# A change to a kernel

A Trainium2 kernel in Tile. Each change is traced through the code before it is run; then its result is given, and at the end why.

## The inputs

From the reference program:

~~~python
D_MODEL = 1024
BATCH = 1
SEQ = 1024
DEPTH = 1
DEC_BATCH = 1
DEC_SEQ = 32
PAST_LEN = 2048
CHUNK = 64
QBLK = 128
PE_DIM = 256
DA_HEADS = 4
DA_HD = 64
DA_VD = 2 * DA_HD
RT_HEADS = 4
RT_KD = 128
RT_VD = 128
D_FF = 2816
CONV_W = 3
N_BUCKETS = 32
MAX_DIST = 128
EPS = 1e-6
ROPE_BASE = 10000.0
DA_Q = DA_HEADS * 2 * DA_HD
DA_K = DA_HEADS * 2 * DA_HD
DA_V = DA_HEADS * DA_VD
RT_Q = RT_HEADS * RT_KD
RT_K = RT_HEADS * RT_KD
RT_V = RT_HEADS * RT_VD
RT_G = RT_HEADS * RT_VD
IN_WIDTHS = (DA_Q, DA_K, DA_V, RT_Q, RT_K, RT_V, RT_G, D_MODEL, D_MODEL)
D_IN = DA_Q + DA_K + DA_V + RT_Q + RT_K + RT_V + RT_G + 2 * D_MODEL
kernel_name = "diffattn_retention_parallel_streaming_encoder"
_first_inputs = setup_inputs
_narrow_inputs = setup_inputs
~~~

The reference program's inputs, by name, type and shape:

~~~text
x_prompt: float32 [1, 1024, 1024]
x_sample: float32 [1, 32, 1024]
p_prompt: float32 [1, 1, 1024, 256]
p_sample: float32 [1, 1, 32, 256]
cache_k: float32 [1, 1, 2048, 4, 128]
cache_v: float32 [1, 1, 2048, 4, 128]
state_ret: float32 [1, 1, 4, 128, 128]
state_conv: float32 [1, 1, 2, 2816]
rel_bias: float32 [32, 4]
g_mix: float32 [1, 1024]
w_in: float32 [1, 1024, 5632]
g_q: float32 [1, 64]
g_k: float32 [1, 64]
lam_q1: float32 [1, 64]
lam_k1: float32 [1, 64]
lam_q2: float32 [1, 64]
lam_k2: float32 [1, 64]
g_da: float32 [1, 128]
g_rt: float32 [1, 128]
w_bd: float32 [1, 512, 1024]
w_br: float32 [1, 512, 1024]
w_o: float32 [1, 1024, 1024]
g_ffn: float32 [1, 1024]
w_g: float32 [1, 1024, 2816]
w_u: float32 [1, 1024, 2816]
conv_w: float32 [1, 3, 2816]
conv_b: float32 [1, 2816]
w_d: float32 [1, 2816, 1024]
g_pe: float32 [1, 1024]
w_pe: float32 [1, 256, 1024]
w_pg: float32 [1, 1024, 1024]
~~~

## The kernel

This version passes the check below. Parts that the changes do not touch are left out, as marked.

~~~python
from contextlib import ExitStack
import numpy as np
import concourse.bass as bass
import concourse.tile as tile
from concourse import mybir
from concourse._compat import with_exitstack
F32 = mybir.dt.float32
F32R = mybir.dt.float32r
I32 = mybir.dt.int32
AF = mybir.ActivationFunctionType
ALU = mybir.AluOpType
AX = mybir.AxisListType
SEQ, DEC, D, PAST, FF, PED = 1024, 32, 1024, 2048, 2816, 256
T = SEQ + DEC
H = 4
KD = D // 128
NT = SEQ // 128
NF = FF // 128
NKT = PAST // 128
HT = T // 2
SC = HT // 2
CW = 352
CHUNKS = [(i * CW, CW) for i in range(T // CW)]
EPS = 1e-6
LAM0 = 0.2
MAGIC = 1597463007.0
C_RM, C_F, C_V, C_MASK, C_J, C_JS = 0, 512, 576, 590, 846, 974
C_ID = C_JS + 64
NC_CONST = C_ID + 128
def _gamma(h):
    return 1.0 - 2.0 ** (-5.0 - h)
def _constants():
    c = np.zeros((128, NC_CONST), np.float64)
    i = np.arange(128)
    j = np.arange(256)
    c[:, C_MASK:C_MASK + 256] = np.where((i[:, None] < 64) & (j[None, :] >= 192), -1e30, 0.0)
    c[127 - i, C_J + i] = 1.0
    c[i, C_ID + i] = 1.0
    for m in range(2):
        q = np.arange(32)
        c[127 - q, C_JS + m * 32 + q] = 1.0
    scale = 128.0 ** -0.5
    for h in range(H):
        g = _gamma(h)
        c[:, C_RM + h * 128:C_RM + (h + 1) * 128] = np.where(
            i[None, :] >= i[:, None], g ** (-(i[:, None] + 1.0)) * scale, 0.0)
        c[:, C_V + h] = g ** (i + 1.0)
# ... lines 48 to 60 left out
    large = 8 + (np.log(nf / np.float32(8)) / np.float32(np.log(16.0)) * np.float32(8)).astype(np.int32)
    bucket = np.where(rel > 0, 16, 0) + np.where(n < 8, n, np.minimum(large, 15))
    hot = np.zeros((32, 384), np.float32)
    hot[bucket, np.arange(383)] += 1.0
    hot[15, :383] -= 1.0
    return c.astype(np.float32), rot.astype(np.float32), hot
@with_exitstack
def layer_kernel(ctx: ExitStack, tc: tile.TileContext, I, O):
    nc = tc.nc
    V, S, PE, G = nc.vector, nc.scalar, nc.tensor, nc.gpsimd
    def pool(name, bufs=1, stack=ctx, **kw):
        return stack.enter_context(tc.tile_pool(name=name, bufs=bufs, **kw))
    dram = pool("scratch", space=bass.MemoryType.DRAM)
    const = pool("const")
    wp = pool("wp")
    mp = pool("mp")
    sp = pool("sp")
    ap_ = pool("act")
    pg = pool("pg", bufs=3, space=bass.MemoryType.PSUM)
    ps_ = pool("ps", bufs=3, space=bass.MemoryType.PSUM)
    pm = pool("pm", bufs=2, space=bass.MemoryType.PSUM)
    d_xT = dram.tile([KD * 128, T], F32, name="d_xT")
    d_od = dram.tile([H * 128, T], F32, name="d_od")
    d_or = dram.tile([H * 128, T], F32, name="d_or")
    d_gt = dram.tile([2 * KD * 128, T], F32, name="d_gt")
    d_h = dram.tile([KD * 128, T], F32, name="d_h")
    d_pp = dram.tile([KD * 128, T], F32, name="d_pp")
    d_s = dram.tile([NF * 128, T], F32, name="d_s")
    d_vs = dram.tile([DEC, H * 128], F32, name="d_vs")
    d_b = dram.tile([H, 384], F32, name="d_b")
    def load(out, in_):
        nc.sync.dma_start(out=out, in_=in_)
    def store(out, in_):
        G.dma_start(out=out, in_=in_)
    def gt(n=512):
        return pg.tile([128, 512], F32, name="gt", tag="g")[:, :n]
    def st(n=512):
        return ps_.tile([128, 512], F32, name="st", tag="s")[:, :n]
    def mt(n=512):
        return pm.tile([128, 512], F32, name="mt", tag="m")[:, :n]
    def mtile(n=512, dt=F32):
        return mp.tile([128, n], dt, name="mtile", tag="M", bufs=3)
    def etile():
        return mp.tile([128, CW], F32, name="etile", tag="E", bufs=3)
    def small(n, name="sm", bufs=6):
        return sp.tile([128, n], F32, name=name, tag=f"{name}{n}", bufs=bufs)
    def copy(out, in_):
        return S.activation(out, in_, AF.Copy)
    def after(ins, other):
        tc.add_manual_dep(ins.ins, other.ins.name,
                          mybir.DependencyInfo(mybir.DependencyClass.NoSync, mybir.DependencyReason.DATA),
                          reason="order")
        return ins
    def rsqrt_steps(y, ss, n, scale, eps=EPS):
        v = small(n, "rsv", 2)
        t = small(n, "rst", 2)
        V.tensor_scalar(out=v, in0=ss, scalar1=scale, scalar2=eps, op0=ALU.mult, op1=ALU.add)
        yield
        V.tensor_scalar(out=y.bitcast(I32), in0=v.bitcast(I32), scalar1=-0.5, scalar2=MAGIC,
                        op0=ALU.mult, op1=ALU.add)
        yield
        for _ in range(3):
# ... lines 123 to 127 left out
            yield
    def rsqrt(y, ss, n, scale, eps=EPS):
        for _ in rsqrt_steps(y, ss, n, scale, eps):
            pass
    ident = const.tile([128, 128], F32, name="ident")
# ... lines 133 to 135 left out
    ones = const.tile([128, 1], F32, name="ones")
    V.memset(ones, 1.0)
    convw = const.tile([128, 110], F32, name="convw")
    cvec = const.tile([128, 49], F32, name="cvec")
    convb = cvec[:, 0:22]
    gffn, gpe = cvec[:, 30:38], cvec[:, 38:46]
    gmix = const.tile([128, 8], F32, name="gmix")
    gda = const.tile([128, 3], F32, name="gda")
# ... lines 144 to 147 left out
    def vectors():
# ... lines 149 to 151 left out
        S.dma_start(out=vraw[0:22, 128:256], in_=I["conv_b"].rearrange("o (f p) -> (o f) p", p=128))
        for n, nm in enumerate(("g_mix", "g_ffn", "g_pe")):
            S.dma_start(out=vraw[22 + 8 * n:30 + 8 * n, 128:256], in_=I[nm].rearrange("o (f p) -> (o f) p", p=128))
        S.dma_start(out=vraw[46:47, 128:256], in_=I["g_da"])
        S.dma_start(out=vraw[47:48, 128:256], in_=I["g_rt"])
# ... lines 157 to 163 left out
        V.tensor_scalar(out=gda[:, 0:1], in0=cvec[:, 46:47], scalar1=1.0 - LAM0, scalar2=None, op0=ALU.mult)
        V.tensor_scalar(out=gda[:, 1:2], in0=cvec[:, 47:48], scalar1=0.5, scalar2=None, op0=ALU.mult)
        V.tensor_scalar(out=gda[:, 2:3], in0=cvec[:, 48:49], scalar1=0.125, scalar2=None, op0=ALU.mult)
    def load_w(pieces, width=1024):
        raw = wp.tile([128, 1024], F32, name="wraw", tag="raw", bufs=2)
        for o, w, src in pieces:
            if len(src.shape) == 3:
                k = src.shape[1]
                load(raw[:, 0:width].rearrange("p (k c) -> p k c", k=k)[:, :, o:o + w], src)
            else:
                load(raw[:, o:o + w], src)
        return raw
    def split_w(pieces, width=1024):
        raw = pieces if not isinstance(pieces, list) else load_w(pieces, width)
        parts = []
        for c in range(0, width, 512):
            hi = wp.tile([128, 512], F32R, name="whi", tag="hi", bufs=6)
            lo = wp.tile([128, 512], F32R, name="wlo", tag="lo", bufs=6)
            r = raw[:, c:c + 512]
            S.activation(hi, r, AF.Copy)
            V.tensor_tensor(out=lo, in0=r, in1=hi.bitcast(F32), op=ALU.subtract)
            parts.append((hi, lo))
        return lambda c0, n: tuple(x[:, c0 % 512:c0 % 512 + n] for x in parts[c0 // 512])
    def w_unit(w, cols, kt=KD, late_split=False):
        halves = []
        for h0 in range(0, kt, 4):
            pcs, o = [], 0
            for c0, wd in cols:
                pcs.append((o, wd, w[h0 * 128:(h0 + 4) * 128, c0:c0 + wd].rearrange("(k p) c -> p k c", p=128)))
                o += wd
            halves.append(load_w(pcs) if late_split else split_w(pcs))
        if late_split:
            return halves
        return w_get(halves)
    def w_get(halves):
        return lambda k: halves[k // 4]((k % 4) * 256, 256)
    def mm3(ps, ws, xs, first=True, last=True):
        n = len(ws)
        for i in range(n):
            (wh, wl), (xh, xl) = ws[i], xs[i]
            PE.matmul(ps, wh, xh, start=first and i == 0, stop=False)
            PE.matmul(ps, wh, xl, start=False, stop=False)
            PE.matmul(ps, wl, xh, start=False, stop=last and i == n - 1)
    def split_x(hi, lo, src, scale=None):
        if scale is None:
            S.activation(hi, src, AF.Copy)
            V.tensor_tensor(out=lo, in0=src, in1=hi.bitcast(F32), op=ALU.subtract)
        else:
            S.activation(hi, src, AF.Copy, scale=scale)
            V.scalar_tensor_tensor(out=lo, in0=src, scalar=scale, in1=hi.bitcast(F32),
                                   op0=ALU.mult, op1=ALU.subtract)
    def fm(get, j, xs, c0, n):
        ps = gt(n)
        ks = range(len(xs))
        mm3(ps, [tuple(a[:, j * 128:(j + 1) * 128] for a in get(k)) for k in ks],
            [tuple(a[:, c0:c0 + n] for a in xs[k]) for k in ks])
        return ps
    def act_pair(pl, tag, bufs):
        return tuple(pl.tile([128, T], F32R, name="apair", tag=tag, bufs=bufs) for _ in range(2))
    def bcast_rows(dst, r):
        for b0 in range(0, T, 512):
            n = min(512, T - b0)
            ps = mt()
            for o in range(0, n, 128):
                k = min(128, n - o)
                t = (b0 + o) // 128
                PE.matmul(ps[:, o:o + k], r[0:k, t:t + 1].to_broadcast([k, 128]), ident[0:k, 0:k],
                          start=True, stop=True)
            V.tensor_copy(dst[:, b0:b0 + n], ps[:, :n])
    rstd_b = const.tile([128, T], F32, name="rstd_b")
    w_in = I["w_in"][0]
    A = [act_pair(ap_, "A", 16) for _ in range(KD)]
    def gate_unit(u):
        get = w_unit(w_in, [(3584 + u * 256, 256)])
        for j in range(2):
            for c0, n in CHUNKS:
                ps = fm(get, j, A, c0, n)
                z = etile()
                V.tensor_tensor(out=z[:, :n], in0=ps, in1=rstd_b[:, c0:c0 + n], op=ALU.mult)
                S.activation(z[:, :n], z[:, :n], AF.Tanh, scale=0.5)
                r0 = (u * 2 + j) * 128
                store(d_gt[r0:r0 + 128, c0:c0 + n], z[:, :n])
    with ExitStack() as p1s:
        p1 = pool("p1", stack=p1s)
        def ftile(dt=F32):
            return p1.tile([128, T], dt, name="ft", tag="F", bufs=6)
        def ztile():
            return p1.tile([128, 8, 128], F32, name="zt", tag="Z", bufs=3)
        def vtile():
            return p1.tile([128, 8, 128], F32, name="vt", tag="V", bufs=3)
        def ptile(dt=F32):
            return p1.tile([128, 1024], dt, name="pt", tag="P", bufs=3)
        def otile():
            return p1.tile([128, 8, 128], F32, name="ot", tag="O", bufs=1)
        asam = p1.tile([128, KD, 64], F32R, name="asam")
        ssx = const.tile([128, 9], F32, name="ssx")
        V.memset(ssx, 1.0)
        rstd = const.tile([128, 9], F32, name="rstd")
        def tok(t):
            return 128 if t < 8 else 32
        def qk_weights(h, late_split=False):
            return w_unit(w_in, [(h * 128, 128), (512 + h * 128, 128)], late_split=late_split)
# ... lines 266 to 274 left out
        def step():
            if steps:
                next(steps.pop(0)[0], None)
# ... lines 278 to 330 left out
        cst = p1.tile([128, C_MASK], F32, name="cst")
        cosr = p1.tile([128, T], F32, name="cosr")
        sinr = p1.tile([128, T], F32, name="sinr")
        def rotary_tables():
            load(cst, I["c_cst"][:, 0:C_MASK])
            for i in range(2):
                load(cosr[64 * i:64 * i + 64, :], I["c_rot"][0:64, :])
                load(sinr[64 * i:64 * i + 64, :], I["c_rot"][64:128, :])
            bcast_rows(rstd_b, rstd)
            V.tensor_tensor(out=cosr, in0=cosr, in1=rstd_b, op=ALU.mult)
            V.tensor_tensor(out=sinr[0:64, :], in0=sinr[0:64, :], in1=rstd_b[0:64, :], op=ALU.mult)
            V.scalar_tensor_tensor(out=sinr[64:128, :], in0=sinr[64:128, :], scalar=-1.0, in1=rstd_b[64:128, :],
                                   op0=ALU.mult, op1=ALU.mult)
            V.scalar_tensor_tensor(out=sgn, in0=cst[:, C_V + 13:C_V + 14], scalar=nlam,
                                   in1=cst[:, C_V + 12:C_V + 13], op0=ALU.mult, op1=ALU.add)
        gk = p1.tile([128, 64], F32, name="gk")
        S.dma_start(out=gk, in_=I["g_k"].to_broadcast([128, 64]))
        lam2 = p1.tile([128, 2], F32, name="lam2")
        nlam = p1.tile([128, 1], F32, name="nlam")
        sgn = p1.tile([128, 1], F32, name="sgn")
        rb = p1.tile([32, 4], F32, name="rb")
        bias = p1.tile([128, H, 256], F32, name="bias")
        bias_s = p1.tile([128, 2, 160], F32, name="bias_s")
# ... lines 354 to 382 left out
        qs = p1.tile([128, H, 128], F32R, name="qs")
# ... lines 384 to 386 left out
        ks_h = p1.tile([128, H, 32], F32R, name="ks_h")
        ks_l = p1.tile([128, H, 32], F32R, name="ks_l")
        vrs = p1.tile([32, H, 128], F32, name="vrs")
        def tok_unit(get, evac):
            for t in range(9):
                n = 128 if t < 8 else 32
# ... lines 393 to 408 left out
        def qk_unit(h):
            z = [ztile(), ztile()]
            zs = p1.tile([32, 2, 128], F32, name="zs", tag="zs", bufs=1)
            def evac(t, ps):
                if t < 8:
                    for i in range(2):
                        S.activation(z[i][:, t, :], ps[:, i * 128:i * 128 + 128], AF.Copy, scale=rstd[:, t:t + 1])
                else:
                    S.activation(zs, ps.rearrange("p (a b) -> p a b", a=2), AF.Copy, scale=rstd[0:32, 8:9])
# ... lines 418 to 483 left out
            def evac(t, ps):
                if t < 8:
                    for i in range(2):
                        S.activation(v2[i][:, t, :], ps[:, i * 128:i * 128 + 128], AF.Copy, scale=rstd[:, t:t + 1])
                else:
                    dst = vrs[:, 2 * hp:2 * hp + 2, :].rearrange("p a b -> p (a b)") if not outs else ps
                    V.tensor_scalar(out=dst, in0=ps, scalar1=rstd[0:32, 8:9], scalar2=None, op0=ALU.mult)
                    if outs:
                        store(O["v_sample"][0, 0, :, 2 * hp:2 * hp + 2, :].rearrange("p h d -> p (h d)"), ps)
                        store(d_vs[:, hp * 256:hp * 256 + 256], ps)
# ... lines 494 to 498 left out
        def out_ss(n):
            ss = small(n, "ssn", 2)
            V.memset(ss, 1.0)
            return ss
        def out_evac(dst, src, ss, scale=1.0):
            S.activation(dst, src, AF.Square, scale=scale, accum_out=ss)
            S.activation(dst, src, AF.Copy, scale=scale)
        def head_norm(o3, ss, n):
            np_ = o3.shape[0]
            r = small(n, "rn", 2)
            rsqrt(r, ss, n, 1.0 / 128)
            V.tensor_tensor(out=o3, in0=o3, in1=r[0:np_, :].unsqueeze(2).to_broadcast([np_, n, 128]), op=ALU.mult)
# ... lines 511 to 673 left out
        def gr_unit(hp):
            get = w_unit(w_in, [(3072 + hp * 256, 256)])
            for j in range(2):
                g = ftile()
                for c0, n in CHUNKS:
                    ps = fm(get, j, A, c0, n)
                    z, t = etile(), etile()
                    V.tensor_tensor(out=z[:, :n], in0=ps, in1=rstd_b[:, c0:c0 + n], op=ALU.mult)
                    S.activation(t[:, :n], z[:, :n], AF.Tanh, scale=0.5)
                    V.scalar_tensor_tensor(out=g[:, c0:c0 + n], in0=t[:, :n], scalar=1.0, in1=z[:, :n],
                                           op0=ALU.add, op1=ALU.mult)
                sgr[2 * hp + j] = g
        def ret(h):
            q, k = qkr.pop(h)
            v = vts.pop(h)
            g = sgr.pop(h)
            gam = _gamma(h)
            gq = cst[:, C_V + h:C_V + h + 1]
# ... lines 692 to 695 left out
            os_ = p1.tile([32, 1, 128], F32, name="os_", tag="os_", bufs=1)
# ... lines 697 to 716 left out
            for b in range(2):
# ... lines 718 to 722 left out
                V.tensor_tensor(out=at.rearrange("p (a b) -> p a b", a=4), in0=ps.rearrange("p (a b) -> p a b", a=4),
                                in1=rm.unsqueeze(1).to_broadcast([128, 4, 128]), op=ALU.mult)
                po = mt()
                for i in range(4):
# ... lines 727 to 751 left out
            rsqrt(orr, oss, 9, 1.0 / 128)
            V.tensor_tensor(out=o, in0=o, in1=orr[:, 0:8].unsqueeze(2).to_broadcast([128, 8, 128]), op=ALU.mult)
            V.tensor_scalar(out=os_[:, 0, :], in0=os_[:, 0, :], scalar1=orr[0:32, 8:9], scalar2=None, op0=ALU.mult)
            for b in range(3):
# ... lines 756 to 778 left out
        att(1)
        qk_prep(2)
        v_unit(1024, 1, True)
        gate_unit(1)
        qk_unit(3)
        att(2)
        gate_unit(2)
        gate_unit(3)
        qk_prep(3)
        att(3)
        gate_unit(4)
        gr_unit(0)
        att_sample(0)
        v_unit(2560, 0, False)
        qkr_unit(0)
        ret(0)
        qkr_unit(2)
        qkr_unit(1)
        ret(1)
        att_sample(1)
        v_unit(2560, 1, False)
        gr_unit(1)
        ret(2)
        qkr_unit(3)
        ret(3)
        gate_unit(5)
        gate_unit(6)
    lp = pool("late")
    def xtile(dt=F32):
        return lp.tile([128, T], dt, name="lx", tag="X", bufs=13)
    def ytile(n=T, dt=F32):
        return lp.tile([128, n], dt, name="ly", tag="Y", bufs=6, padded_shape=[128, 1060])
    def snap():
        return lp.tile([128, SC], F32, name="snap", tag="S", bufs=8)
    on = [0]
    def o_tile():
        on[0] += 1
        return xtile(F32R) if on[0] <= 13 else ytile(dt=F32R)
    outs = {}
    for nm, src in (("d", d_od), ("r", d_or)):
        for h in range(H):
            hi, lo = o_tile(), o_tile()
            raw = ytile()
            load(raw, src[h * 128:(h + 1) * 128, :])
            split_x(hi, lo, raw)
            outs[nm, h] = (hi, lo)
    for u in range(7, 8):
        gate_unit(u)
    xd = [outs["d", h] for h in range(H)]
    xr = [outs["r", h] for h in range(H)]
    mix = [[ap_.tile([128, 2, HT], F32R, name="mix", tag="A", bufs=16) for _ in range(2)] for _ in range(KD)]
    for u in range(4):
        gd = w_unit(I["w_bd"][0], [(u * 256, 256)], 4)
        gr = w_unit(I["w_br"][0], [(u * 256, 256)], 4)
        for j in range(2):
            m = u * 2 + j
            td, tr = ytile(), ytile()
            load(td, d_gt[m * 128:(m + 1) * 128, :])
            load(tr, d_gt[(KD + m) * 128:(KD + m + 1) * 128, :])
            for c0, n in CHUNKS:
                cs = slice(c0, c0 + n)
                pd = fm(gd, j, xd, c0, n)
                pr = fm(gr, j, xr, c0, n)
                t1, t2 = etile(), etile()
                V.scalar_tensor_tensor(out=t1[:, :n], in0=td[:, cs], scalar=1.0, in1=pd, op0=ALU.add, op1=ALU.mult)
                V.scalar_tensor_tensor(out=t2[:, :n], in0=tr[:, cs], scalar=1.0, in1=pr, op0=ALU.add, op1=ALU.mult)
                V.tensor_tensor(out=t1[:, :n], in0=t1[:, :n], in1=t2[:, :n], op=ALU.add)
                for a, e in ((c0, min(c0 + n, HT)), (max(c0, HT), c0 + n)):
                    if a < e:
                        mt_, o = mix[m][a // HT], a // HT * HT
                        split_x(mt_[:, 0, a - o:e - o], mt_[:, 1, a - o:e - o], t1[:, a - c0:e - c0])
    def sq_add(acc, src, m):
        if acc is None:
            acc = ytile()
            S.activation(acc, src, AF.Square)
            return acc
        sq = ytile()
        for c0, n in CHUNKS if m == KD - 1 else [(0, T)]:
            cs = slice(c0, c0 + n)
            S.activation(sq[:, cs], src[:, cs], AF.Square)
            (V if m >= KD - 2 else G).tensor_tensor(out=acc[:, cs], in0=acc[:, cs], in1=sq[:, cs], op=ALU.add)
        return acc
    def rms_rows(acc):
        ps = mt(16)
        ss = small(9, "ss9", 1)
        V.memset(ss, 1.0)
        for t in range(9):
            n = 128 if t < 8 else 32
            PE.matmul(ps[0:n, t:t + 1], acc[:, t * 128:t * 128 + n], ones, start=True, stop=True)
        V.tensor_copy(ss[:, 0:8], ps[:, 0:8])
        V.tensor_copy(ss[0:32, 8:9], ps[0:32, 8:9])
        r = small(9, "r9", 1)
        rsqrt(r, ss, 9, 1.0 / D)
        rb_ = ytile()
        for b0, pt in ((0, mt()), (512, st()), (1024, st())):
            n = min(512, T - b0)
            for o in range(0, n, 128):
                k = min(128, n - o)
                t = (b0 + o) // 128
                PE.matmul(pt[:, o:o + k], r[0:k, t:t + 1].to_broadcast([k, 128]), ident[0:k, 0:k],
                          start=True, stop=True)
            if b0 == 512:
                copy(rb_[:, b0:b0 + n], pt)
            else:
                V.tensor_copy(rb_[:, b0:b0 + n], pt[:, :n])
        return rb_
    seq_last = [None]
    def seq(ins):
        if seq_last[0] is not None:
            after(ins, seq_last[0])
        seq_last[0] = ins
    ORDER = ("b11", "b21", "t2", "t1", "t3", "t4", "b22")
    KH = KD // 2
    ops = {nm: [] for nm in ORDER}
    def build(items):
        todo = []
        def low():
            t, src, scale = todo.pop(0)
            if scale is None:
                seq(V.tensor_tensor(out=t[:, 1, :], in0=src, in1=t[:, 0, :].bitcast(F32), op=ALU.subtract))
            else:
                seq(V.scalar_tensor_tensor(out=t[:, 1, :], in0=src, scalar=scale, in1=t[:, 0, :].bitcast(F32),
                                           op0=ALU.mult, op1=ALU.subtract))
        for nm, prep, src, scale in items:
            if prep is not None:
                seq(prep())
            if nm is None:
                continue
            pl, tag, bufs = (ap_, "A", 16) if ORDER.index(nm) < 4 else (lp, "X", 13)
            t = pl.tile([128, 2, HT], F32R, name="op" + nm, tag=tag, bufs=bufs)
            S.activation(t[:, 0, :], src, AF.Copy, scale=1.0 if scale is None else scale)
            ops[nm].append(t)
            todo.append((t, src, scale))
            if len(todo) > 2:
                low()
# ... lines 914 to 916 left out
    def normed(b, k, kk, c):
        def f():
            return V.scalar_tensor_tensor(out=b[k], in0=b[k], scalar=gffn[:, kk:kk + 1], in1=rb1[:, c:c + HT],
                                          op0=ALU.mult, op1=ALU.mult)
        return f
    def summed(out, in0, in1, op):
        return lambda: V.tensor_tensor(out=out, in0=in0, in1=in1, op=op)
    hx = [xtile() for _ in range(KD)]
    b11, b12 = ([f[:, c:c + HT] for f in hx[0:KH]] for c in (0, HT))
    b21, b22 = ([f[:, c:c + HT] for f in hx[KH:KD]] for c in (0, HT))
    kept = None
    def rms_half(t0, facc):
        nonlocal rb1
        ps = mt(16)
        ss = small(5, "ss5", 2)
        V.memset(ss, 1.0)
        for t in range(5):
            n = 128 if t < 4 else HT - 512
# ... lines 935 to 950 left out
    for hf in range(2):
        t0 = hf * HT
        facc = None
        for i, u in enumerate(range(4) if hf == 0 else range(3, -1, -1)):
# ... lines 955 to 959 left out
            for j in range(2):
# ... lines 961 to 965 left out
                for c0 in (0, SC):
                    ps = fm(get, j, xs, c0, SC)
                    V.scalar_tensor_tensor(out=hm[:, c0:c0 + SC], in0=ps, scalar=0.5, in1=xT[:, c0:c0 + SC],
                                           op0=ALU.mult, op1=ALU.add)
                store(d_h[m * 128:(m + 1) * 128, t0:t0 + HT], hm)
                if facc is None:
                    facc = ytile()[:, 0:HT]
                    S.activation(facc, hm, AF.Square)
                else:
                    sq = ytile()[:, 0:HT]
                    cs = [(0, HT)] if i < 3 or j == 0 else [(0, SC), (SC, HT)]
                    for a, e in cs:
                        S.activation(sq[:, a:e], hm[:, a:e], AF.Square)
                        V.tensor_tensor(out=facc[:, a:e], in0=facc[:, a:e], in1=sq[:, a:e], op=ALU.add)
            if hf == 0 and i == 1:
                pT = [tuple(xtile(F32R) for _ in range(2)) for _ in range(2)]
                for b in range(3):
                    w = 512 if b < 2 else 32
                    pr = ytile()[:, 0:1024].rearrange("p (a c) -> p a c", a=4)
                    if b < 2:
                        load(pr, I["p_prompt"][0, 0, b * 512:(b + 1) * 512, :].rearrange("(a p) c -> p a c", p=128))
                    else:
                        load(pr[0:32, 0, :], I["p_sample"][0, 0])
                    for k in range(2):
                        ps = st()
                        for c in range(0, w, 128):
                            n = min(128, w)
                            PE.transpose(ps[:, c:c + n], pr[0:n, c // 128, k * 128:(k + 1) * 128], ident[0:n, 0:n])
                        split_x(pT[k][0][:, b * 512:b * 512 + w], pT[k][1][:, b * 512:b * 512 + w], ps[:, :w])
            if hf == 1 and i == 0:
                rms_half(0, first)
            elif hf == 1 and i < 3:
                build([("b11", normed(b11, k, k, 0), b11[k], None) for k in range(KH)] if i == 1 else
                      [("b21", normed(b21, k, k + KH, 0), b21[k], None) for k in range(KH)])
        first = first if hf else facc
    rms_half(HT, facc)
    for u in range(4):
        get = w_get([split_w([(0, 256, I["w_pe"][0, :, u * 256:u * 256 + 256].rearrange("(k p) c -> p k c", p=128))],
                             width=512)])
        for j in range(2):
            m = u * 2 + j
            for c0, n in CHUNKS:
                ps = fm(get, j, pT, c0, n)
                z = etile()
                copy(z[:, :n], ps)
                load(d_pp[m * 128:(m + 1) * 128, c0:c0 + n], z[:, :n])
    t1, t3 = [], []
    for k in range(KH):
        tt = ytile()
        t1.append(tt[:, 0:HT])
        t3.append(tt[:, HT:T])
    items = []
    for k in range(KH):
        items += [(None, normed(b22, k, k + KH, HT), None, None), (None, normed(b12, k, k, HT), None, None),
                  (None, summed(t3[k], b22[k], b12[k], ALU.subtract), None, None),
                  (None, summed(t1[k], b11[k], b12[k], ALU.subtract), None, None),
                  ("t2", summed(b11[k], t3[k], b11[k], ALU.add), b11[k], -1.0)]
    items += [("t1", None, t1[k], None) for k in range(KH)]
    items += [("t3", None, t3[k], None) for k in range(KH)]
    items += [("t4", summed(b21[k], b11[k], b21[k], ALU.subtract), b21[k], None) for k in range(KH)]
    items += [("b22", None, b22[k], None) for k in range(KH)]
    build(items)
    def half_w(src):
        hi = wp.tile([128, 512], F32R, name="whi", tag="hi", bufs=6)
        lo = wp.tile([128, 512], F32R, name="wlo", tag="lo", bufs=6)
        h3, l3 = (x.rearrange("p (k c) -> p k c", k=4) for x in (hi, lo))
        S.activation(h3, src, AF.Copy)
        V.tensor_tensor(out=l3, in0=src, in1=h3.bitcast(F32), op=ALU.subtract)
        return hi, lo
    def strassen_w(w, c0):
        r0 = wp.tile([128, 1024], F32, name="wraw", tag="raw", bufs=2)
        r1 = lp.tile([128, 1024], F32, name="wraw1", tag="raw1", bufs=2)
# ... lines 1038 to 1041 left out
        g = {}
        g["b11"] = half_w(a11)
        g["b21"] = half_w(a12)
        g["t4"] = half_w(a22)
        G.tensor_tensor(out=a22, in0=a22, in1=a21, op=ALU.add)
        G.tensor_tensor(out=a21, in0=a21, in1=a11, op=ALU.add)
        G.tensor_tensor(out=a11, in0=a11, in1=a22, op=ALU.add)
        g["t2"] = half_w(a11)
        g["t1"] = half_w(a22)
        g["t3"] = half_w(a21)
        G.tensor_tensor(out=a12, in0=a12, in1=a11, op=ALU.add)
        g["b22"] = half_w(a12)
        return g
    def strassen(g, x, put):
        cs = [0, SC]
        B = [gt(SC) for _ in cs]
        E = [mt(SC) for _ in cs]
        Dp = [st(SC) for _ in cs]
        s1, s2, s3 = ([snap() for _ in cs] for _ in range(3))
        def product(ps, nm, c0, start):
            wh, wl = g[nm]
            n = len(x[nm])
            for k in range(n):
                ws = slice(k * 128, k * 128 + 128)
                xh, xl = x[nm][k][:, 0, c0:c0 + SC], x[nm][k][:, 1, c0:c0 + SC]
                PE.matmul(ps, wh[:, ws], xh, start=start and k == 0, stop=False, skip_group_check=True)
                PE.matmul(ps, wh[:, ws], xl, start=False, stop=False, skip_group_check=True)
                PE.matmul(ps, wl[:, ws], xh, start=False, stop=k == n - 1, skip_group_check=True)
        for i, c in enumerate(cs):
            product(B[i], "b11", c, True)
            copy(s1[i], B[i])
        for i, c in enumerate(cs):
            product(E[i], "b21", c, True)
            put(0, c, s1[i], E[i])
        for i, c in enumerate(cs):
            product(B[i], "t2", c, False)
            copy(s2[i], B[i])
        for i, c in enumerate(cs):
            product(Dp[i], "t1", c, True)
        for i, c in enumerate(cs):
            product(B[i], "t3", c, False)
            copy(s3[i], B[i])
            put(1, HT + c, s3[i], Dp[i])
        for i, c in enumerate(cs):
            product(B[i], "t4", c, False)
            put(1, c, None, B[i])
        for i, c in enumerate(cs):
            product(Dp[i], "b22", c, False)
            put(0, HT + c, s2[i], Dp[i])
    cout = const.tile([128, 4, NF], F32, name="cout")
    def put_rows(dst, gap):
        def put(i, c0, sn, ps):
            pieces = [(c0, c0 + SC)]
            if c0 + SC > SEQ:
                pieces = [(c0, SEQ), (SEQ, c0 + SC)]
            for a, b in pieces:
                o = dst[i][:, a + (gap if a >= SEQ else 0):b + (gap if a >= SEQ else 0)]
                p = ps[:, a - c0:b - c0]
                if sn is None:
                    S.activation(o, p, AF.Copy, scale=-1.0)
                elif i:
                    V.scalar_tensor_tensor(out=o, in0=p, scalar=-1.0, in1=sn[:, a - c0:b - c0],
                                           op0=ALU.mult, op1=ALU.subtract)
                else:
                    V.tensor_tensor(out=o, in0=p, in1=sn[:, a - c0:b - c0], op=ALU.add)
        return put
    for b in range(NF // 2):
        wg = strassen_w(I["w_g"][0], b * 256)
        gg = [ytile(1060) for _ in range(2)]
        for j in range(2):
            ft = 2 * b + j
            V.memset(gg[j][:, 0:2], 0.0)
            V.tensor_copy(gg[j][:, 1026:1028], convw[:, 66 + ft:110:NF])
        strassen(wg, ops, put_rows([g[:, 2:1060] for g in gg], 2))
        ys = []
        for j in range(2):
            ft, g = 2 * b + j, gg[j]
            V.tensor_copy(cout[:, 0:2, ft], g[:, 1024:1026])
            V.tensor_copy(cout[:, 2:4, ft], g[:, 1058:1060])
            y = ytile(1060)[:, 0:1058]
            V.tensor_scalar(out=y, in0=g[:, 0:1058], scalar1=convw[:, ft:ft + 1], scalar2=convb[:, ft:ft + 1],
                            op0=ALU.mult, op1=ALU.add)
            V.scalar_tensor_tensor(out=y, in0=g[:, 1:1059], scalar=convw[:, NF + ft:NF + ft + 1], in1=y,
                                   op0=ALU.mult, op1=ALU.add)
            V.scalar_tensor_tensor(out=y, in0=g[:, 2:1060], scalar=convw[:, 2 * NF + ft:2 * NF + ft + 1], in1=y,
                                   op0=ALU.mult, op1=ALU.add)
            S.activation(y, y, AF.Gelu_apprx_tanh)
            ys.append(y)
        wu = strassen_w(I["w_u"][0], b * 256)
        ss = [ytile() for _ in range(2)]
        strassen(wu, ops, put_rows(ss, 0))
        for j in range(2):
            ft = 2 * b + j
            for a, e, o in ((0, SEQ, 0), (SEQ, T, 2)):
                G.tensor_tensor(out=ss[j][:, a:e], in0=ss[j][:, a:e], in1=ys[j][:, a + o:e + o], op=ALU.mult)
            load(d_s[ft * 128:(ft + 1) * 128, :], ss[j])
    ps = mt()
    PE.transpose(ps[0:88, 0:128], cout.rearrange("p a f -> p (a f)"), ident)
    ct = mtile()
    V.tensor_copy(ct[0:88, 0:128], ps[0:88, 0:128])
    store(O["conv_prompt"].rearrange("o b w (f p) -> (o b w f) p", p=128), ct[0:44, 0:128])
    store(O["conv_sample"].rearrange("o b w (f p) -> (o b w f) p", p=128), ct[44:88, 0:128])
    hT = [None] * KD
    f2 = []
    acc2 = [None]
    nx = [0]
    def f2_tile():
        nx[0] += 1
        if nx[0] <= 5:
            return xtile(F32R)
        return ap_.tile([128, T], F32R, name="f2", tag="A", bufs=16)
    def fin(m):
        fp = (f2_tile(), f2_tile())
        acc2[0] = sq_add(acc2[0], hT[m], m)
        for c0, n in CHUNKS if m == KD - 1 else [(0, T)]:
            cs = slice(c0, c0 + n)
            split_x(fp[0][:, cs], fp[1][:, cs], hT[m][:, cs], gpe[:, m:m + 1])
        f2.append(fp)
    for k0 in [0] + list(range(2, NF, 4)):
        r = 4 if k0 else 2
        xs = []
        for k in range(k0, k0 + r):
            raw = ytile() if k0 > 2 else ap_.tile([128, T], F32, name="sraw", tag="A", bufs=16)
            load(raw, d_s[k * 128:(k + 1) * 128, :])
            hi, lo = (ap_.tile([128, T], F32R, name="sA", tag="A", bufs=16) for _ in range(2))
            split_x(hi, lo, raw)
            xs.append((hi, lo))
        for u in range(4):
            get = w_get([split_w([(0, 256, I["w_d"][0, k0 * 128:(k0 + r) * 128, u * 256:u * 256 + 256].rearrange(
                "(k p) c -> p k c", p=128))], width=r * 256)])
            for j in range(2):
                m = u * 2 + j
                if not k0:
                    hT[m] = xtile()
                    load(hT[m], d_h[m * 128:(m + 1) * 128, :])
                for c0, n in CHUNKS:
                    ps = fm(get, j, xs, c0, n)
                    V.tensor_tensor(out=hT[m][:, c0:c0 + n], in0=hT[m][:, c0:c0 + n], in1=ps, op=ALU.add)
                if k0 + r == NF:
                    fin(m)
    rb2 = rms_rows(acc2[0])
    for u in range(4):
        get = w_unit(I["w_pg"][0], [(u * 256, 256)])
        for j in range(2):
            m = u * 2 + j
            pp = ytile()
            load(pp, d_pp[m * 128:(m + 1) * 128, :])
            for c0, n in CHUNKS if m < KD - 1 else [(0, 448), (448, 448), (896, 160)]:
                cs = slice(c0, c0 + n)
                pq = fm(get, j, f2, c0, n)
                z = etile() if n <= CW else mtile()
                V.tensor_tensor(out=z[:, :n], in0=pq, in1=rb2[:, cs], op=ALU.mult)
                S.activation(z[:, :n], z[:, :n], AF.Tanh, scale=0.5)
                V.scalar_tensor_tensor(out=z[:, :n], in0=z[:, :n], scalar=1.0, in1=pp[:, cs], op0=ALU.add, op1=ALU.mult)
                V.scalar_tensor_tensor(out=hT[m][:, cs], in0=z[:, :n], scalar=0.5, in1=hT[m][:, cs],
                                       op0=ALU.mult, op1=ALU.add)
            put = load if m == KD - 1 else store
            for t0, t1 in ((0, 4), (4, 8), (8, 9)) if m < KD - 1 else ((0, 4), (4, 7), (7, 9)):
                ps = mt()
                yt = mtile()
                w = (min(t1, 8) - t0) * 128
                for t in range(t0, t1):
                    n = 128 if t < 8 else 32
                    PE.transpose(ps[0:n, (t - t0) * 128:(t - t0) * 128 + 128], hT[m][:, t * 128:t * 128 + n], ident)
                if w:
                    copy(yt[:, 0:w], ps[:, 0:w])
                    put(O["y_prompt"][0, t0 * 128:t0 * 128 + w, m * 128:(m + 1) * 128].rearrange(
                        "(a p) f -> p a f", p=128), yt[:, 0:w].rearrange("p (a f) -> p a f", f=128))
                if t1 == 9:
                    V.tensor_copy(yt[0:32, w:w + 128], ps[0:32, w:w + 128])
                    put(O["y_sample"][0, :, m * 128:(m + 1) * 128], yt[0:32, w:w + 128])
_INS = ["x_prompt", "x_sample", "p_prompt", "p_sample", "cache_k", "cache_v", "state_ret", "state_conv",
        "rel_bias", "g_mix", "w_in", "g_q", "g_k", "lam_q1", "lam_k1", "lam_q2", "lam_k2", "g_da", "g_rt",
        "w_bd", "w_br", "w_o", "g_ffn", "w_g", "w_u", "conv_w", "conv_b", "w_d", "g_pe", "w_pe", "w_pg"]
_OUTS = [("y_prompt", (1, SEQ, D)), ("y_sample", (1, DEC, D)),
         ("k_prompt", (1, 1, SEQ, H, 128)), ("v_prompt", (1, 1, SEQ, H, 128)),
# ... lines 1218 to 1220 left out
def kernel(**inputs):
# ... lines 1222 to 1225 left out
    vals = [(n, np.ascontiguousarray(inputs[n])) for n in _INS]
    vals += list(zip(("c_cst", "c_rot", "c_hot"), _constants()))
    for name, a in vals:
        arrays[f"in_{name}"] = a
        ins[name] = nc.dram_tensor(f"in_{name}", a.shape, mybir.dt.from_np(a.dtype), kind="ExternalInput").ap()
    for name, shape in _OUTS:
        outs[name] = nc.dram_tensor(f"out_{name}", shape, F32, kind="ExternalOutput").ap()
    with tile.TileContext(nc, schedule_with_timeline_sim=True) as tc:
        layer_kernel(tc, ins, outs)
    r = _run(nc, [arrays], core_ids=[0])
    return tuple(r.results[0][f"out_{name}"] for name, _ in _OUTS)
~~~

## The check

Each version is built for the chip and then run in the instruction-level simulator with its race detector on. The run must end, and the outputs must be finite and agree with the reference within bounds. A version can fail by a data race, a semaphore race, a deadlock, NaN or inf, wrong values, a read of memory that it has not written, or a refusal by the build. The simulator fills memory that was never written with NaN and refuses most reads of bytes that still belong to an earlier tile. Tile gives a tile its slot at its first write; tiles of one tag take their slots in the order in which the code first writes them, while other ready work may be reordered; a deadlock over slots is found when the kernel is built. The race detector takes semaphore waits and drains, with what follows from them, as order. Queue order serves between TensorE's matmuls and transposes, except in the row-tile case below; on another engine it does not order a compute instruction's write after an earlier compute instruction's read, whatever the distance. It also counts as data races, when nothing orders them, two engines on one PSUM bank and 32-partition quadrant, reads included; two matmuls from different row tiles of one tiling mode into one bank and quadrant; and two Pool instructions in which different Q7 cores both read or both write the same 16 partitions, the cores being counted from each operand's start partition. A wait on an engine's compute instruction covers its earlier compute instructions. Most reads of SBUF or PSUM bytes last written under another tensor's name are refused, padding included.

## Change 1, to the kernel above

~~~diff
--- before.py
+++ after.py
@@ -17,6 +17,7 @@
 NT = SEQ // 128
 NF = FF // 128
 NKT = PAST // 128
+NB = NF // 2
 HT = T // 2
 SC = HT // 2
 CW = 352
@@ -85,7 +86,7 @@
     d_gt = dram.tile([2 * KD * 128, T], F32, name="d_gt")
     d_h = dram.tile([KD * 128, T], F32, name="d_h")
     d_pp = dram.tile([KD * 128, T], F32, name="d_pp")
-    d_s = dram.tile([NF * 128, T], F32, name="d_s")
+    d_q = dram.tile([7 * NB * 128, HT], F32, name="d_q")
     d_vs = dram.tile([DEC, H * 128], F32, name="d_vs")
     d_b = dram.tile([H, 384], F32, name="d_b")
     def load(out, in_):
@@ -803,11 +804,13 @@
         ret(3)
         gate_unit(5)
         gate_unit(6)
-    lp = pool("late")
+    lps = ctx.enter_context(ExitStack())
+    lp = pool("late", stack=lps)
+    ybufs = 6
     def xtile(dt=F32):
         return lp.tile([128, T], dt, name="lx", tag="X", bufs=13)
     def ytile(n=T, dt=F32):
-        return lp.tile([128, n], dt, name="ly", tag="Y", bufs=6, padded_shape=[128, 1060])
+        return lp.tile([128, n], dt, name="ly", tag="Y", bufs=ybufs, padded_shape=[128, 1060])
     def snap():
         return lp.tile([128, SC], F32, name="snap", tag="S", bufs=8)
     on = [0]
@@ -1089,6 +1092,10 @@
             product(Dp[i], "b22", c, False)
             put(0, HT + c, s2[i], Dp[i])
     cout = const.tile([128, 4, NF], F32, name="cout")
+    QROWS = ("b11", "t2", "b21", "b22", "t3", "t1", "t4")
+    def q_rows(n, cnt, b, nb=1):
+        v = d_q.rearrange("(n b p) c -> n b p c", n=7, p=128)[n:n + cnt, b:b + nb]
+        return v.rearrange("n b p c -> p (n b) c") if cnt == 1 or nb == 1 else None
     def put_rows(dst, gap):
         def put(i, c0, sn, ps):
             pieces = [(c0, c0 + SC)]
@@ -1134,21 +1141,42 @@
             ft = 2 * b + j
             for a, e, o in ((0, SEQ, 0), (SEQ, T, 2)):
                 G.tensor_tensor(out=ss[j][:, a:e], in0=ss[j][:, a:e], in1=ys[j][:, a + o:e + o], op=ALU.mult)
-            load(d_s[ft * 128:(ft + 1) * 128, :], ss[j])
+        (b11_, b12_), (b21_, b22_), (t3_, t1_) = ((x[:, 0:HT], x[:, HT:T]) for x in (ss[0], ss[1], ys[0]))
+        t4_ = ys[1][:, 0:HT]
+        V.tensor_tensor(out=t3_, in0=b22_, in1=b12_, op=ALU.subtract)
+        V.tensor_tensor(out=t1_, in0=b11_, in1=b12_, op=ALU.subtract)
+        V.tensor_tensor(out=b12_, in0=t3_, in1=b11_, op=ALU.add)
+        V.tensor_tensor(out=t4_, in0=b12_, in1=b21_, op=ALU.subtract)
+        for n, x in ((0, ss[0]), (2, ss[1]), (4, ys[0])):
+            load(q_rows(n, 2, b), x[:, 0:T].rearrange("p (n c) -> p n c", n=2))
+        load(q_rows(6, 1, b), t4_.unsqueeze(1))
     ps = mt()
     PE.transpose(ps[0:88, 0:128], cout.rearrange("p a f -> p (a f)"), ident)
     ct = mtile()
     V.tensor_copy(ct[0:88, 0:128], ps[0:88, 0:128])
     store(O["conv_prompt"].rearrange("o b w (f p) -> (o b w f) p", p=128), ct[0:44, 0:128])
     store(O["conv_sample"].rearrange("o b w (f p) -> (o b w f) p", p=128), ct[44:88, 0:128])
-    hT = [None] * KD
-    f2 = []
+    lps.close()
+    PRODUCTS = ("b21", "b11", "t1", "t2", "t3", "b22", "t4")
+    dn = pool("down")
+    hT = [dn.tile([128, T], F32, name="hT", tag="H", bufs=KD) for _ in range(KD)]
+    for m in range(KD):
+        load(hT[m], d_h[m * 128:(m + 1) * 128, :])
+    r2 = (rstd_b, dn.tile([128, T], F32, name="r2", tag="R", bufs=1))
+    rr = [r2[u // 2][:, u % 2 * HT:u % 2 * HT + HT] for u in range(4)]
+    sbs = ctx.enter_context(ExitStack())
+    sb = pool("sums", stack=sbs)
+    wsum = [None] * 4
+    wv = I["w_d"][0].rearrange("(b j p) c -> j p b c", j=2, p=128)
+    f2 = [None] * KD
     acc2 = [None]
     nx = [0]
     def f2_tile():
         nx[0] += 1
-        if nx[0] <= 5:
-            return xtile(F32R)
+        if nx[0] <= 6:
+            return dn.tile([128, T], F32R, name="f2q", tag="Q", bufs=6)
+        if nx[0] == 7:
+            return dn.tile([128, T], F32R, name="f2r", tag="R", bufs=1)
         return ap_.tile([128, T], F32R, name="f2", tag="A", bufs=16)
     def fin(m):
         fp = (f2_tile(), f2_tile())
@@ -1156,29 +1184,114 @@
         for c0, n in CHUNKS if m == KD - 1 else [(0, T)]:
             cs = slice(c0, c0 + n)
             split_x(fp[0][:, cs], fp[1][:, cs], hT[m][:, cs], gpe[:, m:m + 1])
-        f2.append(fp)
-    for k0 in [0] + list(range(2, NF, 4)):
-        r = 4 if k0 else 2
-        xs = []
-        for k in range(k0, k0 + r):
-            raw = ytile() if k0 > 2 else ap_.tile([128, T], F32, name="sraw", tag="A", bufs=16)
-            load(raw, d_s[k * 128:(k + 1) * 128, :])
-            hi, lo = (ap_.tile([128, T], F32R, name="sA", tag="A", bufs=16) for _ in range(2))
-            split_x(hi, lo, raw)
-            xs.append((hi, lo))
+        f2[m] = fp
+    xo = {}
+    def stage(n, b):
+        nm = PRODUCTS[n]
+        q = QROWS.index(nm)
+        if n == 0:
+            if b % 2 == 0:
+                c = min(2, NB - b)
+                staged = ap_.tile([128, 2, HT], F32, name="stg", tag="A", bufs=16)
+                load(staged[:, 0:c, :], q_rows(q, 1, b, c))
+                xo["raw", b], xo["raw", b + 1] = staged[:, 0, :], staged[:, 1, :]
+            return
+        raw = dn.tile([128, HT], F32, name="stg", tag="T", bufs=3)
+        load(raw, q_rows(q, 1, b)[:, 0, :])
+        split_row(n, b, raw)
+    def split_row(n, b, raw):
+        if n % 2 and b < 6:
+            t = dn.tile([128, 2, HT], F32R, name="oq", tag="Q", bufs=6)
+        else:
+            t = ap_.tile([128, 2, HT], F32R, name="oq", tag="A", bufs=16)
+        split_x(t[:, 0, :], t[:, 1, :], raw, -1.0 if PRODUCTS[n] == "t2" else None)
+        xo[n, b] = t
+    nraw = [0]
+    def raw_w(i, j, u, own=None):
+        src = wv[j][:, :, u * 256 + i * 128:u * 256 + i * 128 + 128]
+        if own is None:
+            nraw[0] += 1
+        if own is None and nraw[0] % 3 != 2:
+            ta, tb = (wp.tile([128, 1024], F32, name="wraw", tag="raw", bufs=2) for _ in range(2))
+            load(ta.rearrange("p (k c) -> p k c", c=128), src[:, 0:8, :])
+            load(tb[:, 0:384].rearrange("p (k c) -> p k c", c=128), src[:, 8:NB, :])
+            return [ta[:, 0:512], ta[:, 512:1024], tb[:, 0:384]]
+        t = own if own is not None else dn.tile([128, NB * 128], F32, name="wr", tag="W", bufs=1)
+        load(t.rearrange("p (k c) -> p k c", c=128), src)
+        return [t[:, 0:512], t[:, 512:1024], t[:, 1024:1408]]
+    def add_w(dst, src):
+        for x, y in zip(dst, src):
+            G.tensor_tensor(out=x, in0=x, in1=y, op=ALU.add)
+        return dst
+    def product_w(n, u):
+        nm = PRODUCTS[n]
+        if nm == "b21":
+            w = raw_w(0, 1, u)
+        elif nm == "b11":
+            w = raw_w(0, 0, u)
+        elif nm == "t4":
+            w = raw_w(1, 1, u)
+        elif nm == "t1":
+            t = sb.tile([128, NB * 128], F32, name="wsum", tag="B", bufs=4)
+            w = wsum[u] = add_w(raw_w(1, 0, u, own=t), raw_w(1, 1, u))
+        elif nm == "t2":
+            w = add_w(wsum[u], raw_w(0, 0, u))
+        elif nm == "b22":
+            w = add_w(wsum[u], raw_w(0, 1, u))
+        else:
+            w = add_w(raw_w(0, 0, u), raw_w(1, 0, u))
+        parts = []
+        for x in w:
+            c = x.shape[1]
+            hi = wp.tile([128, 512], F32R, name="whi", tag="hi", bufs=6)
+            lo = wp.tile([128, 512], F32R, name="wlo", tag="lo", bufs=6)
+            split_x(hi[:, :c], lo[:, :c], x)
+            parts.append((hi, lo))
+        return [tuple(y[:, k % 4 * 128:k % 4 * 128 + 128] for y in parts[k // 4]) for k in range(NB)]
+    def acc_into(dst, src, op=ALU.add):
+        V.tensor_tensor(out=dst, in0=dst, in1=src, op=op)
+    for b in range(NB):
+        stage(0, b)
+    for b in range(NB):
+        split_row(0, b, xo.pop(("raw", b)))
+    for n, nm in enumerate(PRODUCTS):
+        if n == 6:
+            sbs.close()
+            lp, ybufs = pool("last"), 5
         for u in range(4):
-            get = w_get([split_w([(0, 256, I["w_d"][0, k0 * 128:(k0 + r) * 128, u * 256:u * 256 + 256].rearrange(
-                "(k p) c -> p k c", p=128))], width=r * 256)])
-            for j in range(2):
-                m = u * 2 + j
-                if not k0:
-                    hT[m] = xtile()
-                    load(hT[m], d_h[m * 128:(m + 1) * 128, :])
-                for c0, n in CHUNKS:
-                    ps = fm(get, j, xs, c0, n)
-                    V.tensor_tensor(out=hT[m][:, c0:c0 + n], in0=hT[m][:, c0:c0 + n], in1=ps, op=ALU.add)
-                if k0 + r == NF:
+            ws = product_w(n, u)
+            he, ho = hT[2 * u], hT[2 * u + 1]
+            for c0 in (0, SC):
+                ps = gt(SC)
+                mm3(ps, ws, [(xo[n, k][:, 0, c0:c0 + SC], xo[n, k][:, 1, c0:c0 + SC]) for k in range(NB)])
+                a, b_ = slice(c0, c0 + SC), slice(HT + c0, HT + c0 + SC)
+                if nm == "b21":
+                    acc_into(he[:, a], ps)
+                elif nm == "b11":
+                    copy(rr[u][:, a], ps)
+                    acc_into(he[:, a], ps)
+                elif nm == "t1":
+                    acc_into(he[:, b_], ps)
+                    acc_into(ho[:, b_], ps, ALU.subtract)
+                elif nm in ("t2", "t3"):
+                    acc_into(rr[u][:, a], ps)
+                elif nm == "b22":
+                    acc_into(he[:, b_], ps)
+                else:
+                    acc_into(ho[:, a], ps, ALU.subtract)
+            if nm == "t2":
+                acc_into(he[:, HT:T], rr[u])
+            elif nm == "t3":
+                acc_into(ho[:, HT:T], rr[u], ALU.subtract)
+                acc_into(ho[:, 0:HT], rr[u], ALU.subtract)
+            if n < 6:
+                for b in range(3 * u, min(3 * u + 3, NB)):
+                    stage(n + 1, b)
+            else:
+                for m in ((0, 2), (4, 6), (1, 3), (5, 7))[u] if u < 3 else ():
                     fin(m)
+    fin(5)
+    fin(7)
     rb2 = rms_rows(acc2[0])
     for u in range(4):
         get = w_unit(I["w_pg"][0], [(u * 256, 256)])
~~~

### Trace

1. The hunks in order:
 - `NB = NF // 2` = 11.
 - DRAM tile `d_s` becomes `d_q`, with 7*11*128 rows of HT=528.
 - Pool "late" gets its own stack `lps`, and ytile takes `bufs=ybufs`.
 - `QROWS` and `q_rows` are new: views of d_q.
 - The up loop forms t3, t1, t2 and t4 in ss/ys and loads them to d_q.
 - "late" is closed. Pools "down" (tags H, R, Q, T, W) and "sums" (tag B) are opened. rr aliases rstd_b and r2, and f2 tiles go to Q, R and A.
 - The down projection becomes seven products, with `stage`, `split_row`, `raw_w` (wp tag raw bufs=2, or dn tag W bufs=1), `add_w` and `product_w`. PSUM stays on tag g. Pool "last" opens at n == 6.

2. Is the algebra right? Write Aij for output parity i and contraction parity j. The up loop gives t3 = b22-b12, t1 = b11-b12, t2 = t3+b11 and t4 = t2-b21. The weight sums are those of the Winograd form with the second block row of A negated.
 - he[a] gets A01*b21 + A00*b11.
 - he[b] gets (A10+A11)*t1, rr = A00*b11 - (A00+A10+A11)*t2, and (sum+A01)*b22. The minus comes from `-1.0 if PRODUCTS[n] == "t2"`.
 - ho[b] loses the t1 product and rr after t3 was added. ho[a] loses rr and A11*t4.
 The signs agree with C12, C22 and C21. The values are right, provided everything is fed.

3. Does d_q hold what is read? Stores: n=0 from ss[0] = (b11, t2), n=2 from ss[1] = (b21, b22), n=4 from ys[0] = (t3, t1), n=6 t4. QROWS is ("b11","t2","b21","b22","t3","t1","t4"), the same indices. `q_rows(n, 2, b)` is [128,2,528], matching `x[:, 0:T]` split in two. For b=10, `c = min(2, NB - b)` = 1, so only the first half of the staged tile is written, and `xo["raw", 11]` is never popped. No unwritten bytes are read.

4. Do the slots of tag A (16) suffice? The initial staging writes 6 tiles, then 11 split tiles follow. The 17th needs one release, and staged tile 0 is free after b=0 and b=1 are split, which precede b=10. Later an even n holds 11, and an odd n holds 6 in Q and 5 in A, so 11+5=16. During n=6 the f2 tiles take 6 in Q and 1 in R; those in A up to u=2 number 1+2+2=5, beside 11 of t4. fin(5) and fin(7) come after the last product. This fits.

5. Are hT tiles final when fin reads them? Even tiles finish at n=5. At n=6 hT[1] and hT[3] finish at u=0 and u=1, and fin(1), fin(3) stand at u=2. fin(7) is last, so `m == KD - 1` in sq_add still marks the end. Tag R holds r2 until t3 at u=3, before f2 tile 7 is written at n=6. In order.

6. Space: down is 8*4224+4224+6*4224+3*2112+5632 = 75328 bytes per partition, sums is 4*5632 = 22528, together 97856. The closed "late" had at least 13*4224+6*4240+8*1056+2*4096 = 96992. Growth over the printed tags is 864 bytes at most. "last" with 5*4240 = 21200 is below sums. The full total cannot be formed because some allocations are left out. Growth is small, so the sum is skipped.

7. Engines: `add_w` runs on Pool with SBUF operands only. PSUM is read by V and S only, in `acc_into` and `copy`. Each ps is one 264-column bank tile. These operands are legal.

8. Weight buffers: can two raw weights be live at once? In `product_w` the branch for t3 is `w = add_w(raw_w(0, 0, u), raw_w(1, 0, u))`. Both sets are loaded before the first add. `raw_w` uses a pair of raw tiles when `nraw[0] % 3 != 2`, else the single W tile. The pair fills both slots of `tag="raw", bufs=2`, so two pairs at once need four slots.

9. The count of nraw, raised only when `own is None`:
 - n=0 (b21), one call per u: 1 to 4.
 - n=1 (b11): 5 to 8.
 - n=2 (t1): the call with own=t is not counted, the one for A11 is: 9 to 12.
 - n=3 (t2): 13 to 16.
 - n=4 (t3), two per u. u=0: 17 (mod 2, W) and 18 (mod 0, pair). u=1: 19 (mod 1, pair) and 20 (mod 2, W). u=2: 21 (mod 0, pair) and 22 (mod 1, pair).
 So at u=2 both operands take a pair.

10. Does anything free the slots between them? Call 21's ta and tb are read and rewritten by `G.tensor_tensor(out=x, in0=x, in1=y, op=ALU.add)` and then read by split_x. The first add has x in call 21's ta and y in call 22's ta. Call 22's ta gets its slot at its load, which needs call 21's ta or tb released. Both are released only after those adds, and the adds need call 22's data. Tag raw has no third slot, and W is not consulted for mod 0 or 1. Tiles of one tag are first written in code order, so nothing reorders around it. The wait closes on itself.

11. Do the other products meet this? t1 uses own=t in tag B for the first operand. t2 and b22 add one raw to wsum. b21, b11 and t4 use one raw alone. At u=0 and u=1 of t3 one operand is in W. Only u=2 of t3 has two pairs: at u=3, 23 is mod 2 (W) and 24 is mod 0 (pair).

12. Weighing: the algebra, DRAM rows, A slots and fin order close. The cycle over the two raw slots at n=4, u=2 depends on no schedule, since the Python counter fixes it. The forecast is that the scheduler finds no way to give call 22 its slots, and the build reports a deadlock before any simulation.

Verdict before the run: it deadlocks (chance of passing: 3 in 100).

### Result

The version deadlocked.

~~~text
DeadlockException: Deadlock detected!
Tile wr_18868 (needed by I-18869, InstDMACopy from kernel.py::93) is waiting for a slot of tag 'W' of pool 'down' (bufs=1); all of that tag's slots are held by wr_18661.
Tile wraw_18555 (needed by I-18557, InstDMACopy from kernel.py::93) is waiting for a slot of tag 'raw' of pool 'wp' (bufs=2); all of that tag's slots are held by wraw_18551, wraw_18552.
Tile oq_18855 (needed by I-18856, InstActivation from kernel.py::210) is waiting for a slot of tag 'A' of pool 'act' (bufs=16); all of that tag's slots are held by oq_18014, oq_18019, oq_18024, oq_18117, oq_18122, oq_18127, oq_18222, oq_18227, oq_18232, oq_18327, oq_18332, oq_18648, oq_18653, oq_18658, oq_18756, oq_18761.
Tile stg_18955 (needed by I-18956, InstDMACopy from kernel.py::93) is waiting for a slot of tag 'T' of pool 'down' (bufs=3); all of that tag's slots are held by stg_18853, stg_18858, stg_18863.
If the tiles on a line above must be live at the same time, raise bufs= for their tag or give some of them another tag.
  line 1346, in kernel: with tile.TileContext(nc, schedule_with_timeline_sim=True) as tc:
~~~

## Trying a fix

Steps 8 to 10 found this: wraw_18551 and wraw_18552 are call 21's pair, and wraw_18555 is call 22's first tile at n=4, u=2. The lines for W, A and T are later work queued behind it. Each t3 sum needs one operand in W.

~~~diff
--- before.py
+++ after.py
@@ -1240,4 +1240,5 @@
             w = add_w(wsum[u], raw_w(0, 1, u))
         else:
+            nraw[0] = 1
             w = add_w(raw_w(0, 0, u), raw_w(1, 0, u))
         parts = []
~~~

For every u of t3 the first operand now counts 2 and takes W, and the second counts 3 and takes the pair. The pair is released after the adds and W after the splits, so neither waits on a later tile. Products n=5 and n=6 then count 4 to 11 with one raw operand each. No space is added. What remains is a fault that the deadlock hid, such as a race. Chance of passing: 84 in 100.

The patched version passed the check.

The pass shows that the deadlock is gone and that the values of step 2 agree with the reference in the simulator; the patched version was not run on a chip. `nraw[0] = 1` cures the fault: at each u of t3 the operands count 2 and 3. The release of the W tile does wait for the pair, which is loaded after it, since the adds read both; that is harmless, because the pair takes its slots from another tag, which the first operand of the sum no longer uses. The patch adds no slot and no explicit order. It gives up the running rotation across t3, where u=2 now also uses W. The code shows no second product with two counted raw operands.

## Why change 1 failed

The deciding rule is that two operands of one sum, live at once, must fit the slots of their tag together. That a tile gets its slot at its first write comes from the printed check; that it keeps the slot until its accessors finish fits the held slots in the message. Before the change, each `split_w` of the down projection loaded one raw tile at a time, so two slots were enough.

The trace in hindsight. The forecast was right, and steps 8 to 10 decided it. Counting `nraw` only where `own is None` gives 4 calls each for b21, b11, t1 and t2, so t3 runs from 17 to 24, and u=2 alone gets two pairs. The byte sums of step 6 recount to 97856 and 96992; it formed no full total, which would need left-out allocations, and it decided nothing. The failing version left the values of step 2 unsettled, since the build stopped; the patched version, with the same algebra, passed.

To carry over. Where a running counter rotates operands between slot pools, tabulate it at each call that holds two operands at once, and check that the two never demand more slots of one tag than its `bufs`.
